# A change to a kernel

A Trainium2 kernel in raw Bass for eight cores. Each change is traced through the code before it is run; then its result is given, and at the end why.

## The inputs

From the reference program:

~~~python
D_MODEL = 1024
BATCH = 8
SEQ = 8192
DEPTH = 2
HEAD_DIM = 64
SWA_Q_HEADS = 8
SWA_KV_HEADS = 2
SWA_WINDOW = 128
FOX_HEADS = 8
BLOCK = 128
D_FF = 2816
CONV_WIDTH = 3
LN_EPS = 1e-5
NEG_INF = -1e30
FOX_GATE_BIAS_INIT = 3.0
DEEPNORM_ALPHA = (2 * DEPTH) ** 0.25
DEEPNORM_BETA = (8 * DEPTH) ** -0.25
SWA_Q = SWA_Q_HEADS * HEAD_DIM
SWA_KV = SWA_KV_HEADS * HEAD_DIM
FOX_W = FOX_HEADS * HEAD_DIM
SPLIT_SIZES = (SWA_Q, SWA_KV, SWA_KV, FOX_W, FOX_W, FOX_W, FOX_HEADS, D_MODEL, D_MODEL)
N_IN = SWA_Q + 2 * SWA_KV + 3 * FOX_W + FOX_HEADS + 2 * D_MODEL
kernel_name = "hybrid_swa_sink_fox_gated_convffn_deepnorm"
def setup_inputs(seed: int = 0) -> dict:
    key = jax.random.key(seed)
    ks = jax.random.split(key, 16)
    f32 = jnp.float32
    L = DEPTH
    beta = DEEPNORM_BETA
    x = jax.random.normal(ks[0], (BATCH, SEQ, D_MODEL), f32)
    ln_mix_g = 1.0 + 0.02 * jax.random.normal(ks[1], (L, D_MODEL), f32)
    ln_mix_b = 0.02 * jax.random.normal(ks[2], (L, D_MODEL), f32)
    col_scale = np.ones((N_IN,), np.float32)
    va0 = SWA_Q + SWA_KV
    col_scale[va0:va0 + SWA_KV] = beta
    vb0 = SWA_Q + 2 * SWA_KV + 2 * FOX_W
    col_scale[vb0:vb0 + FOX_W] = beta
    w_in = jax.random.normal(ks[3], (L, D_MODEL, N_IN), f32) * (D_MODEL ** -0.5) * jnp.asarray(col_scale)
    bias_off = np.zeros((N_IN,), np.float32)
    f0 = SWA_Q + 2 * SWA_KV + 3 * FOX_W
    bias_off[f0:f0 + FOX_HEADS] = FOX_GATE_BIAS_INIT
    b_in = 0.02 * jax.random.normal(ks[4], (L, N_IN), f32) + jnp.asarray(bias_off)
    attn_sinks = 0.5 * jax.random.normal(ks[5], (L, SWA_Q_HEADS), f32)
    w_proj_a = jax.random.normal(ks[6], (L, SWA_Q, D_MODEL), f32) * (SWA_Q ** -0.5) * beta
    w_proj_b = jax.random.normal(ks[7], (L, FOX_W, D_MODEL), f32) * (FOX_W ** -0.5) * beta
    w_out = jax.random.normal(ks[8], (L, D_MODEL, D_MODEL), f32) * (D_MODEL ** -0.5) * beta
    ln_ffn_g = 1.0 + 0.02 * jax.random.normal(ks[9], (L, D_MODEL), f32)
    ln_ffn_b = 0.02 * jax.random.normal(ks[10], (L, D_MODEL), f32)
    w_ffn_in = jax.random.normal(ks[11], (L, D_MODEL, 2 * D_FF), f32) * (D_MODEL ** -0.5) * beta
    conv_w = jax.random.normal(ks[12], (L, CONV_WIDTH, D_FF), f32) * (CONV_WIDTH ** -0.5)
    conv_b = 0.02 * jax.random.normal(ks[13], (L, D_FF), f32)
    w_ffn_out = jax.random.normal(ks[14], (L, D_FF, D_MODEL), f32) * (D_FF ** -0.5) * beta
    return {"x": x, "ln_mix_g": ln_mix_g, "ln_mix_b": ln_mix_b, "w_in": w_in, "b_in": b_in,
            "attn_sinks": attn_sinks, "w_proj_a": w_proj_a, "w_proj_b": w_proj_b, "w_out": w_out,
            "ln_ffn_g": ln_ffn_g, "ln_ffn_b": ln_ffn_b, "w_ffn_in": w_ffn_in, "conv_w": conv_w,
            "conv_b": conv_b, "w_ffn_out": w_ffn_out}
~~~

## The kernel

This version passes the check below. Parts that the changes do not touch are left out, as marked.

~~~python
from collections import deque
from contextlib import ExitStack
import numpy as np
import concourse.bass as bass
import concourse.mybir as mybir
from concourse.bass_utils import run_bass_kernel_spmd
F32 = mybir.dt.float32
BF16 = mybir.dt.bfloat16
AF = mybir.ActivationFunctionType
ALU = mybir.AluOpType
D = 1024
S = 8192
DEPTH = 2
TT = 512
KC = 8
DFF = 2816
FC = DFF // 128
ALPHA = float((2 * DEPTH) ** 0.25)
# ... lines 19 to 28 left out
class Eng:
# ... lines 30 to 33 left out
    def wait(self, *toks):
        for tok in toks:
            if tok is None:
                continue
            if isinstance(tok, list):
                self.wait(*tok)
                continue
            so, v = tok
            if self.waited.get(id(so), 0) >= v:
                continue
            self.waited[id(so)] = v
            self.e.wait_ge(so.sem, v)
    def sig(self, ins):
        self.s.cnt += 1
        ins.then_inc(self.s.sem, 1)
        return (self.s, self.s.cnt)
    def dma(self, out, in_, so, **kw):
        so.cnt += 16
        self.e.dma_start(out=out, in_=in_, **kw).then_inc(so.sem, 16)
        return (so, so.cnt)
# ... lines 54 to 56 left out
        self.free = [None] * len(bufs)
        self.i = 0
    def get(self):
        idx = self.i % len(self.bufs)
        self.i += 1
        return idx, self.bufs[idx], self.free[idx]
def build_program():
    NT = S // TT
    NB = S // 128
    nc = bass.Bass("TRN2", target_bir_lowering=False)
    def din(name, shape, dt=F32):
        return nc.dram_tensor(name, list(shape), dt, kind="ExternalInput").ap()
    def dscr(name, shape, dt):
        return nc.dram_tensor(name, list(shape), dt, kind="Internal").ap()
    xf = din("xf", [NT, 128, KC, TT])
    w1f_in = din("w1f", [DEPTH, 128, 13, KC, 128])
# ... lines 73 to 79 stand in the diff
    b_g = din("b_g", [DEPTH, 128, 16])
    snk = din("snk", [DEPTH, 2, 1, 4])
    ln_in = din("ln", [DEPTH, 128, 4, KC])
    cw_in = din("cw", [DEPTH, 128, 3, FC])
# ... lines 84 to 89 left out
    HB = [dscr(f"HB{l}", [NT, 128, KC, TT], BF16) for l in range(DEPTH)]
    H2 = dscr("H2", [NT, 128, KC, TT], F32)
    W1F = dscr("W1F", [128, 13, KC, 128], BF16)
# ... lines 93 to 99 stand in the diff
    VBP = dscr("VBP", [4, 128, NB, 192], BF16)
    KP = dscr("KP", [8, 3, S], BF16)
    QP = dscr("QP", [8, 3, S], BF16)
    ED = dscr("ED", [8, S], F32)
    OAT = dscr("OAT", [NT, 128, 4, TT], BF16)
    PE = Eng(nc, nc.tensor, "pe")
    ACT = Eng(nc, nc.scalar, "act")
    DVE = Eng(nc, nc.vector, "dve")
    POOL = Eng(nc, nc.gpsimd, "pool")
    SP = Eng(nc, nc.sync, "sp")
# ... lines 110 to 115 left out
    def so(name):
        if name not in sems:
            sems[name] = SemObj(nc, name)
        return sems[name]
# ... lines 120 to 131 left out
    CR = T_("CR", [128, NT + 1, 8], F32)
    t0 = SP.dma(identf[:], c_ident, so("c0"))
# ... lines 134 to 140 stand in the diff
    nc.vector.memset(CR[:, 0, :], 0.0)
    t_const = DVE.sig(nc.vector.memset(tiny[:], 0.0))
    for E in ENGS:
        E.wait(t_const)
    def barrier(extra=()):
        toks = list(extra)
        toks.append(ACT.sig(act(out=tiny[0:1, 0:1], in_=tiny[0:1, 4:5], func=AF.Identity)))
        toks.append(DVE.sig(nc.vector.memset(tiny[0:1, 1:2], 0.0)))
        toks.append(POOL.sig(nc.gpsimd.memset(tiny[0:1, 2:3], 0.0)))
# ... lines 150 to 165 stand in the diff
            w1f = A("w1f", [128, 13, KC, 128], BF16)
            w1v = A("w1v", [128, KC, 648], BF16)
            bq = A("bq", [128, 13], F32)
            bv = A("bv", [128, 648], F32)
            hb = [A(f"hb{i}", [128, KC, TT], BF16) for i in range(2)]
# ... lines 171 to 191 left out
            banks = Ring([es.enter_context(nc.psum_tensor(uniq(f"pa{i}"), [128, 512], F32)) for i in range(2)])
# ... lines 193 to 195 left out
            o1 = es.enter_context(nc.psum_tensor(uniq("pao1"), [128, 512], F32))
# ... lines 197 to 216 stand in the diff
            SP.dma(skt[0:64, :], snk[l, 1].partition_broadcast(64), so_b)
# ... lines 218 to 220 left out
            ld_tok = [None, None]
# ... lines 222 to 234 stand in the diff
                    else:
                        wt[c] = SP.dma(w1v[:], W1V, so("w1b_13"))
# ... lines 237 to 253 left out
            def proj(c, T):
                bi, bank, bfree = banks.get()
                PE.wait(bfree, wt[c], ld_tok[T % 2])
# ... lines 257 to 259 left out
            def stage_a(n, kcur, kprv, qt, t_q):
                b = n % 4
                out = []
                for which in ((0, 1) if n > 0 else (1,)):
# ... lines 264 to 277 left out
                    DVE.wait(t_s, afree)
# ... lines 279 to 281 left out
                    ACT.wait(t_a, pfree)
# ... lines 283 to 286 left out
            def stage_pv(n, parts, t_v):
                PE.wait(t_v, o_free[0], o_free[1])
# ... lines 289 to 295 left out
            def stage_n1(t_o):
                di, dn, dfree = denr.get()
                DVE.wait(t_o, dfree)
# ... lines 299 to 305 left out
                ACT.wait(t_l, rfree)
# ... lines 307 to 309 left out
            def stage_n2(n, ri, rt, t_r, oai, oat, oafree):
                b = n % 4
                qs = slice(b * 128, (b + 1) * 128)
                DVE.wait(t_r, oafree)
# ... lines 314 to 327 left out
            for T in range(NT):
# ... lines 329 to 336 left out
                ACT.wait(t_mm, kfree)
                t_q = ACT.sig(act(out=kt[:], in_=bank[:], func=AF.Identity, bias=bq[:, 4:5], scale=1.0))
                banks.free[bi] = t_q
                for c in range(4):
                    bi, bank, t_mm = proj(c, T)
                    ACT.wait(t_mm, qfree)
# ... lines 343 to 354 left out
                for b in range(4):
                    bi, bank, bfree = banks.get()
                    PE.wait(bfree, wt[13])
# ... lines 358 to 390 left out
                for b in range(4):
                    n = 4 * T + b
                    parts_n = stage_a(n, (kt, vt), kprv, qt, t_q)
                    for c2 in range(2):
# ... lines 395 to 397 left out
                        ACT.wait(t_mm, sbfree)
# ... lines 399 to 415 left out
                        if b == 0 and c2 == 1:
                            bi, bank, bfree = banks.get()
                            PE.wait(bfree, t_lf)
# ... lines 419 to 431 left out
                        if b == 1 and c2 == 1:
                            bi, bank, bfree = banks.get()
                            PE.wait(bfree, t_dt)
                            t_tr = PE.sig(mm(bank[0:32, 0:128], lhsT=dt_[:].rearrange("p b h -> p (b h)"), rhs=identf[:], start=True, stop=True))
                            hi, (kp, qp, r1, r2, ed), hfree = csr.get()
                            DVE.wait(t_tr, hfree)
                            t_1 = DVE.sig(nc.vector.tensor_copy(out=kp[:, 0, :], in_=bank[0:32, 0:128]))
                            DVE.wait(t_1)
# ... lines 440 to 442 left out
                            DVE.wait(t_3)
# ... lines 444 to 448 left out
                            ACT.wait(t_tr, t_2, hfree)
# ... lines 450 to 453 left out
                            for b2 in range(4):
                                ts = slice(T * TT + b2 * 128, T * TT + (b2 + 1) * 128)
                                ps = slice(b2 * 8, (b2 + 1) * 8)
                                SP.dma(KP[:, :, ts], kp[ps], so(f"pash{hi}"))
                                SP.dma(QP[:, :, ts], qp[ps], so(f"pash{hi}"))
                                tk = SP.dma(ED[:, ts], ed[ps], so(f"pash{hi}"))
# ... lines 460 to 465 stand in the diff
                kar.free[(ki + 2) % 3] = t_mm
                var.free[(vi + 2) % 3] = t_mm
            pn, parts, tv, oai_, oat_, oaf_ = pend_pv
            t_o = stage_pv(pn, parts, tv)
            stage_n2(pn, *stage_n1(t_o), oai_, oat_, oaf_)
            barrier(list(stores.values()))
    def phase_b(l):
        hres = xf if l == 0 else H2
        hdst = outT if l == DEPTH - 1 else H2
        with ExitStack() as es:
# ... lines 476 to 478 left out
            hb = A("hb", [128, KC, TT], BF16)
            oab = A("oab", [128, 4, TT], BF16)
            ob = [A(f"ob{i}", [128, 4, TT], BF16) for i in range(2)]
            mg = A("mg", [128, KC, TT], BF16)
            hb1 = A("hb1", [128, KC, TT], BF16)
            actb = A("actb", [128, FC, TT], BF16)
            gbr = Ring([A(f"gb{i}", [128, TT + 2], F32) for i in range(2)])
            tr = Ring([A(f"t{i}", [128, TT], F32) for i in range(3)])
            thr = Ring([A(f"th{i}", [128, TT], F32) for i in range(2)])
            sqr = Ring([A(f"sq{i}", [128, TT], F32) for i in range(2)])
            tmr = Ring([A(f"tm{i}", [128, TT], F32) for i in range(2)])
            acc_r = A("accr", [128, TT], F32)
            acc_q = A("accq", [128, TT], F32)
            mean_s = A("mean", [128, TT], F32)
            var_s = A("vars", [128, TT], F32)
            rstd_s = A("rstd", [128, TT], F32)
            nmr_s = A("nmr", [128, TT], F32)
            hst = Ring([A(f"hst{i}", [128, TT], BF16) for i in range(2)])
            halo = [A(f"halo{i}", [128, FC, 2], F32) for i in range(2)]
            bg = A("bg", [128, 16], F32)
            lnp = A("lnp", [128, 4, KC], F32)
            cwt = A("cwt", [128, 3, FC], F32)
            cbt = A("cbt", [128, FC], F32)
# ... lines 502 to 504 left out
            pr = Ring([A(f"fp{i}", [128, 2, TT], BF16) for i in range(3)])
# ... lines 506 to 511 stand in the diff
            sps = es.enter_context(nc.psum_tensor(uniq("fS"), [128, 2, 2, 512], F32))
            ssl = Ring([sps[:, 0], sps[:, 1]])
            oA = es.enter_context(nc.psum_tensor(uniq("fOA"), [128, 512], F32))
            oB = es.enter_context(nc.psum_tensor(uniq("fOB"), [128, 512], F32))
            banks = Ring([es.enter_context(nc.psum_tensor(uniq(f"pb{i}"), [128, 512], F32)) for i in range(2)])
# ... lines 517 to 525 left out
            t_i = DVE.sig(nc.vector.memset(halo[1][:], 0.0))
            DVE.wait(t_b)
# ... lines 528 to 541 stand in the diff
            wnext = [0]
            wuse = [0]
# ... lines 544 to 550 stand in the diff
                    if any(wbusy[a:a + units]):
                        return
# ... lines 553 to 558 stand in the diff
                    wpos[0] = a + units
                    wnext[0] += 1
            def wget():
                i = wuse[0]
                wuse[0] += 1
                view, tk, a, units = winfo.pop(i)
                return view, tk, (a, units)
            def wdone(span, tok):
                a, units = span
                for u in range(a, a + units):
                    wfree[u] = tok
                    wbusy[u] = False
                wfetch()
# ... lines 572 to 582 left out
            pp_free = [None, None]
# ... lines 584 to 590 stand in the diff
            def load_chunk(i):
# ... lines 592 to 628 left out
            def fox_tile(T):
# ... lines 630 to 645 left out
                Q = qt[T % 2]
                s_out = {}
                def emit_s(ui):
# ... lines 649 to 675 left out
                    ACT.wait(t_s, pfree)
# ... lines 677 to 685 left out
                def emit_pv(ui):
# ... lines 687 to 693 left out
                    if first:
                        PE.wait(o_free[0], o_free[1])
                    PE.wait(t_p)
                    mm(oA[:, c0:TT], lhsT=vch[s][:, jj, 0:128], rhs=pb[:, 0, c0:TT], start=first, stop=fin)
                    t_o = PE.sig(mm(oB[:, c0:TT], lhsT=vch[s][:, jj, 64:192], rhs=pb[:, 1, c0:TT], start=first, stop=fin))
                    pr.free[pi] = t_o
                    if jj == CB - 1 or j == 4 * T + 3:
                        ch_free[s] = t_o
                        load_chunk(ci + 2)
                    if j == 4 * T - 1:
# ... lines 704 to 710 stand in the diff
                        e_free[0] = t_e
                        load_e(i + 1)
# ... lines 713 to 747 stand in the diff
                for ui in range(n + LOOK):
# ... lines 749 to 757 left out
                    yield cost
                while bgq:
                    bgq.popleft()()
# ... lines 761 to 767 stand in the diff
            oa_free = [None]
# ... lines 769 to 773 left out
            hb1_free = [None]
            act_tok = [None]
            act_free = [None]
# ... lines 777 to 786 stand in the diff
                SP.wait(hb_free[0], oa_free[0])
                hb_tok[0] = SP.dma(hb[:], HB[l][T], so("pbhb"))
# ... lines 789 to 794 left out
            def stats_chunk(h, m, t_r):
                qi, sq, qfree = sqr.get()
                ACT.wait(t_r, qfree)
                t_q = ACT.sig(act(out=sq[:], in_=h[:, m, :], func=AF.Square))
                if m == 0:
                    DVE.wait(t_r, acc["pe"])
                    acc["ar"] = DVE.sig(nc.vector.tensor_copy(out=acc_r[:], in_=h[:, 0, :]))
                    POOL.wait(t_q, acc["pe"])
                    acc["aq"] = POOL.sig(nc.gpsimd.tensor_copy(out=acc_q[:], in_=sq[:]))
                else:
                    DVE.wait(t_r, acc["ar"])
                    acc["ar"] = DVE.sig(nc.vector.tensor_tensor(out=acc_r[:], in0=acc_r[:], in1=h[:, m, :], op=ALU.add))
# ... lines 807 to 813 stand in the diff
                b2, k2, f2 = banks.get()
                PE.wait(acc["aq"], f2)
                t_2 = PE.sig(mm(k2[:], lhsT=onesf[:], rhs=acc_q[:], start=True, stop=True))
                acc["pe"] = t_2
                DVE.wait(t_1)
                t_m = DVE.sig(nc.vector.tensor_scalar(out=mean_s[:], in0=k1[:], scalar1=1.0 / D, scalar2=None, op0=ALU.mult))
                banks.free[b1] = t_m
                DVE.wait(t_m)
                t_v = DVE.sig(nc.vector.tensor_tensor(out=var_s[:], in0=mean_s[:], in1=mean_s[:], op=ALU.mult))
                DVE.wait(t_v, t_2)
                t_v = DVE.sig(nc.vector.scalar_tensor_tensor(out=var_s[:], in0=k2[:], scalar=1.0 / D, in1=var_s[:], op0=ALU.mult, op1=ALU.subtract))
                banks.free[b2] = t_v
                ACT.wait(t_v)
                t_l = ACT.sig(act(out=var_s[:], in_=var_s[:], func=AF.Ln, bias=eps_t[:, 0:1], scale=1.0))
                ACT.wait(t_l, rs["dve"])
                t_r = ACT.sig(act(out=rstd_s[:], in_=var_s[:], func=AF.Exp, scale=-0.5))
                def nmr():
# ... lines 831 to 837 stand in the diff
                t_a = DVE.sig(nc.vector.tensor_tensor(out=tb[:], in0=h[:, m, :], in1=rstd_s[:], op=ALU.mult))
                rs["dve"] = t_a
                POOL.wait(t_a)
# ... lines 841 to 871 stand in the diff
                        if l < DEPTH - 1:
                            hi, hs, hfree = hst.get()
                            POOL.wait(t_o, hfree)
                            t_h = POOL.sig(nc.gpsimd.tensor_copy(out=hs[:], in_=h[:, m - 1, :]))
                            SP.wait(t_h)
                            hst.free[hi] = SP.dma(HB[l + 1][T, :, m - 1, :], hs[:], so(f"pbhs{hi}"))
                            stores[("hs", hi)] = hst.free[hi]
                            fr.append(t_h)
                        h_free[T % 2] = fr
# ... lines 881 to 887 stand in the diff
                return ins
            def gp(T):
                O = ob[T % 2]
                for m in range(KC):
                    view, wtok, span = wget()
                    PE.wait(wtok, hb_tok[0], oa_tok[0])
                    pair = []
                    for x in range(2):
# ... lines 896 to 902 stand in the diff
                        ACT.wait(t_g, hfree)
                        t_th = ACT.sig(act(out=th[:], in_=bank[:], func=AF.Tanh, bias=bg[:, 8 * x + m:8 * x + m + 1], scale=0.5))
                        banks.free[bi] = t_th
                        tick()
                        yield 4.0
                        bi, bank, bfree = banks.get()
                        src = oab if x == 0 else O
                        if x == 1 and m == 0:
                            PE.wait(ob_tok[T])
                        PE.wait(bfree)
                        t_y = PE.sig(group(view, 16 + 4 * x, src, 4, bank, 0, 4))
                        ti, tb, tfree = tr.get()
                        DVE.wait(t_y, t_th, tfree)
# ... lines 916 to 919 left out
                        tick()
                        yield 4.0
                    wdone(span, t_y)
# ... lines 923 to 928 stand in the diff
                load_hb(T + 1)
            def dense_iter(T):
                h = hbuf[T % 2]
                for m in range(KC):
                    view, wtok, span = wget()
# ... lines 934 to 940 stand in the diff
                    DVE.wait(t_mm, h_tok[T % 2])
# ... lines 942 to 991 stand in the diff
                    banks.free[bi] = t_ge
                    POOL.wait(gfree)
                    t_hl = POOL.sig(nc.gpsimd.tensor_copy(out=gb[:, 0:2], in_=hin[:, f, :]))
                    ti, tb, tfree = tr.get()
                    POOL.wait(t_ge, tfree)
# ... lines 997 to 1028 stand in the diff
                    wdone(span, t_mm)
                    DVE.wait(t_mm)
                    t_r = DVE.sig(nc.vector.scalar_tensor_tensor(out=h[:, m, :], in0=h[:, m, :], scalar=2.0 * ALPHA, in1=bank[:], op0=ALU.mult, op1=ALU.add))
                    banks.free[bi] = t_r
                    stats_chunk(h, m, t_r)
# ... lines 1034 to 1042 stand in the diff
                la = lb = True
                while la or lb:
# ... lines 1045 to 1059 left out
            for _ in fox_tile(0):
                pass
# ... lines 1062 to 1067 stand in the diff
                    for _ in dense_iter(T):
                        pass
            barrier(list(stores.values()))
# ... lines 1071 to 1090 left out
def host_layout(inputs):
    f = lambda a: np.ascontiguousarray(np.asarray(a, dtype=np.float32))
    w_in, b_in = f(inputs["w_in"]), f(inputs["b_in"])
    L = w_in.shape[0]
# ... lines 1095 to 1101 left out
    w1v = parts(w_in[:, :, vcols]).transpose(0, 2, 1, 3)
    blk = lambda w, nm: parts(w).reshape(L, -1, 128, nm, 128).transpose(0, 3, 2, 1, 4)
# ... lines 1104 to 1110 stand in the diff
        wfo=flat(blk(f(inputs["w_ffn_out"]), KC)),
        b_q=fm(b_in[:, fcols]), b_v=f(b_in[:, vcols].reshape(L, 1, 648)), b_g=fm(b_in[:, O_GA:O_GA + 2048]),
# ... lines 1113 to 1121 left out
    common.update(c_ident=ident, c_negm=negm, c_tri=tri, c_swam=swam)
# ... lines 1123 to 1130 left out
~~~

## The check

Each version is built for the chip and then run in the instruction-level simulator with its race detector on. The run must end, and the outputs must be finite and agree with the reference within bounds. A version can fail by a data race, a semaphore race, a deadlock, NaN or inf, wrong values, a read of memory that it has not written, or a refusal by the build. The simulator fills memory that was never written with NaN and refuses most reads of bytes that still belong to an earlier tile.

## Change 1, to the kernel above

~~~diff
--- before.py
+++ after.py
@@ -73,7 +73,7 @@
     w1v_in = din("w1v", [DEPTH, 128, KC, 648])
     wpost_in = din("wpost", [DEPTH, KC, 128, 24 * 128])
     wo_in = din("wo", [DEPTH, KC, 128, 8 * 128])
-    wf_in = din("wf", [DEPTH, FC, 128, 16 * 128])
+    wf_in = din("wf", [DEPTH, 2 * FC, 128, 8 * 128])
     wfo_in = din("wfo", [DEPTH, KC, 128, FC * 128])
     b_q = din("b_q", [DEPTH, 128, 13])
     b_v = din("b_v", [DEPTH, 1, 648])
@@ -93,7 +93,7 @@
     W1V = dscr("W1V", [128, KC, 648], BF16)
     WPOST = dscr("WPOST", [DEPTH, KC, 128, 24 * 128], BF16)
     WO = dscr("WO", [DEPTH, KC, 128, 8 * 128], BF16)
-    WF = dscr("WF", [DEPTH, FC, 128, 16 * 128], BF16)
+    WF = dscr("WF", [DEPTH, 2 * FC, 128, 8 * 128], BF16)
     WFO = dscr("WFO", [DEPTH, KC, 128, FC * 128], BF16)
     QBP = dscr("QBP", [NT, 128, 4, TT], BF16)
     KBP = dscr("KBP", [4, 128, S], BF16)
@@ -134,7 +134,7 @@
     t3 = SP.dma(trif[:], c_tri, so("c3"))
     t1 = POOL.dma(identb[:], c_ident, so("c1"))
     t2 = POOL.dma(negmb[:], c_negm, so("c2"))
-    xc = [POOL.dma(HB[0][0], xf[0], so("xc0"))]
+    xc = [None]
     DVE.wait(t0, t1, t2, t3)
     nc.vector.memset(onesf[:], 1.0)
     nc.vector.memset(eps_t[:], 4.0 * EPS)
@@ -150,16 +150,25 @@
         for E in ENGS:
             E.wait(*toks)
     cast_tok = {}
-    def cast_post(l):
+    def cast_jobs(l):
+        jobs = []
+        def job(dst, src, key):
+            def run():
+                cast_tok[key] = POOL.dma(dst, src, so(f"wc_{key[0]}{key[1]}"))
+            jobs.append(run)
+        if l > 0:
+            for c in range(13):
+                job(W1F[:, c], w1f_in[l, :, c], ("w1", l))
+            job(W1V, w1v_in[l], ("w1", l))
         for m in range(KC):
-            POOL.dma(WPOST[l, m], wpost_in[l, m], so(f"wc{l}"))
+            job(WPOST[l, m], wpost_in[l, m], ("po", l))
         for m in range(KC):
-            cast_tok[l] = POOL.dma(WO[l, m], wo_in[l, m], so(f"wc{l}"))
-    def cast_ffn(l):
-        for f in range(FC):
-            POOL.dma(WF[l, f], wf_in[l, f], so(f"wc{l}"))
+            job(WO[l, m], wo_in[l, m], ("wo", l))
+        for f in range(0, 2 * FC, 2):
+            job(WF[l, f:f + 2], wf_in[l, f:f + 2], ("wf", l))
         for m in range(KC):
-            cast_tok[l] = POOL.dma(WFO[l, m], wfo_in[l, m], so(f"wc{l}"))
+            job(WFO[l, m], wfo_in[l, m], ("wd", l))
+        return deque(jobs)
     def phase_a(l):
         with ExitStack() as es:
             A = lambda name, shape, dt: es.enter_context(nc.sbuf_tensor(uniq(name), shape, dt))
@@ -197,20 +206,16 @@
             wt = [None] * 14
             worder = [4, 0, 1, 2, 3, 13, 5, 6, 7, 8, 9, 10, 11, 12]
             if l == 0:
+                t_x0 = POOL.dma(hb[0][:], xf[0], so("xc0"))
                 for c in worder:
                     if c < 13:
                         wt[c] = POOL.dma(w1f[:, c], w1f_in[0, :, c], so(f"w1_{c}"))
                     else:
                         wt[c] = POOL.dma(w1v[:], w1v_in[0], so("w1_13"))
-                for T in range(1, NT):
-                    xc.append(POOL.dma(HB[0][T], xf[T], so(f"xc{T % 16}")))
-                cast_post(0)
-                cast_ffn(0)
-                for c in range(13):
-                    POOL.dma(W1F[:, c], w1f_in[1, :, c], so("wc_w1"))
-                cast_tok["w1"] = POOL.dma(W1V, w1v_in[1], so("wc_w1"))
-                cast_post(1)
-                cast_ffn(1)
+                jobs = cast_jobs(0)
+                per = -(-len(jobs) // max(1, NT - 2))
+                for T in (1, 2):
+                    xc.append(POOL.dma(HB[0][T], xf[T], so(f"xc{T % 4}")))
             so_b = so("pab")
             SP.dma(bq[:], b_q[l], so_b)
             SP.dma(mk[:], c_swam, so_b)
@@ -222,13 +227,16 @@
             hb_free = [None, None]
             def load(T):
                 p = T % 2
+                if l == 0 and T == 0:
+                    ld_tok[0] = t_x0
+                    return
                 SP.wait(hb_free[p])
                 if l == 0:
                     SP.wait(xc[T])
                 ld_tok[p] = SP.dma(hb[p][:], HB[l][T], ld_sem[p])
             load(0)
             if l > 0:
-                SP.wait(cast_tok["w1"])
+                SP.wait(cast_tok[("w1", l)])
                 for c in worder:
                     if c < 13:
                         wt[c] = SP.dma(w1f[:, c], W1F[:, c], so(f"w1b_{c}"))
@@ -460,6 +468,15 @@
                             csr.free[hi] = tk
                             stores[("sh", hi)] = tk
                     pend_pv = (n, parts_n, t_v, oai, oat, oafree)
+                if l == 0:
+                    POOL.wait(t_mm)
+                    if T == 0:
+                        POOL.dma(HB[0][0], xf[0], so("xc0"))
+                    if T + 3 < NT:
+                        xc.append(POOL.dma(HB[0][T + 3], xf[T + 3], so(f"xc{(T + 3) % 4}")))
+                    for _ in range(per):
+                        if jobs:
+                            jobs.popleft()()
                 hb_free[p] = t_mm
                 qar.free[qi] = t_mm
                 kprv = (kt, vt)
@@ -506,6 +523,7 @@
             er = [A(f"fe{i}", [128, TT], F32) for i in range(2)]
             ua = [A(f"fu{i}", [128, TT], F32) for i in range(2)]
             rec = A("frec", [128, TT], F32)
+            nu = A("fnu", [128, TT], F32)
             kaug = [A(f"fka{i}", [64, TT], BF16) for i in range(2)]
             qaug = [A(f"fqa{i}", [64, TT], BF16) for i in range(2)]
             btr = [A(f"fbt{i}", [128, NB, 8], F32) for i in range(2)]
@@ -528,14 +546,17 @@
             t_bg = DVE.sig(nc.vector.tensor_scalar(out=bg[:], in0=bg[:], scalar1=0.5, scalar2=None, op0=ALU.mult))
             ACT.wait(t_b, t_bg)
             POOL.wait(t_b, t_i)
-            SP.wait(t_i, cast_tok[l])
-            wseq = [(WPOST[l, m], 3, 24 * 128) for m in range(KC)]
+            SP.wait(t_i)
+            jobs = cast_jobs(l + 1) if l + 1 < DEPTH else deque()
+            per = -(-len(jobs) // max(1, NT - 1))
+            post = [(WPOST[l, m], 3, 24 * 128, "po") for m in range(KC)]
+            wseq = list(post)
             for T in range(NT):
-                wseq += [(WO[l, m], 1, 8 * 128) for m in range(KC)]
+                wseq += [(WO[l, m], 1, 8 * 128, "wo") for m in range(KC)]
                 if T + 1 < NT:
-                    wseq += [(WPOST[l, m], 3, 24 * 128) for m in range(KC)]
-                wseq += [(WF[l, f], 2, 16 * 128) for f in range(FC)]
-                wseq += [(WFO[l, m], 3, FC * 128) for m in range(KC)]
+                    wseq += post
+                wseq += [(WF[l, i], 1, 8 * 128, "wf") for i in range(2 * FC)]
+                wseq += [(WFO[l, m], 3, FC * 128, "wd") for m in range(KC)]
             wfree = [None] * NWU
             wbusy = [False] * NWU
             wpos = [0]
@@ -544,7 +565,7 @@
             winfo = {}
             def wfetch():
                 while wnext[0] < len(wseq):
-                    src, units, cols = wseq[wnext[0]]
+                    src, units, cols, key = wseq[wnext[0]]
                     a = wpos[0]
                     if a + units > NWU:
                         a = 0
@@ -553,6 +574,7 @@
                     for u in range(a, a + units):
                         SP.wait(wfree[u])
                         wbusy[u] = True
+                    SP.wait(cast_tok[(key, l)])
                     view = wring[:, a * WUNIT:a * WUNIT + cols]
                     tk = SP.dma(view, src, so(f"wr{wnext[0] % 16}"))
                     winfo[wnext[0]] = (view.rearrange("p (c n) -> p c n", n=128), tk, a, units)
@@ -584,7 +606,7 @@
             ob_tok = {}
             ob_free = [None, None]
             o_free = [None, None]
-            u_free = [None, None]
+            u_free = [None]
             rec_free = [None]
             bt_free = [None, None]
             bgq = deque()
@@ -704,7 +726,7 @@
                         while bgq:
                             bgq.popleft()()
                         i = 4 * T + p
-                        DVE.wait(t_o, u_free[0], u_free[1], e_tok[i])
+                        DVE.wait(t_o, u_free[0], e_tok[i])
                         nc.vector.tensor_tensor(out=ua[0][:], in0=oA[:], in1=er[0][:], op=ALU.mult)
                         t_e = DVE.sig(nc.vector.tensor_tensor(out=ua[1][:], in0=oB[:], in1=er[1][:], op=ALU.mult))
                         o_free[0] = o_free[1] = t_e
@@ -713,35 +735,34 @@
                     if j == 4 * T + 3:
                         while bgq:
                             bgq.popleft()()
-                        DVE.wait(t_o, u_free[0], u_free[1])
+                        DVE.wait(t_o, u_free[0], o_free[0], rec_free[0])
                         if T == 0:
-                            nc.vector.tensor_copy(out=ua[0][:], in_=oA[:])
-                            t_u = DVE.sig(nc.vector.tensor_copy(out=ua[1][:], in_=oB[:]))
+                            nc.vector.tensor_copy(out=nu[0:64, :], in_=oA[0:64, :])
+                            nc.vector.tensor_copy(out=rec[0:64, :], in_=oA[64:128, :])
+                            nc.vector.tensor_copy(out=nu[64:128, :], in_=oB[64:128, :])
+                            t_u = DVE.sig(nc.vector.tensor_copy(out=rec[64:128, :], in_=oB[0:64, :]))
                         else:
-                            DVE.wait(o_free[0])
-                            nc.vector.tensor_tensor(out=ua[0][:], in0=oA[:], in1=ua[0][:], op=ALU.add)
-                            t_u = DVE.sig(nc.vector.tensor_tensor(out=ua[1][:], in0=oB[:], in1=ua[1][:], op=ALU.add))
+                            nc.vector.tensor_tensor(out=nu[0:64, :], in0=oA[0:64, :], in1=ua[0][0:64, :], op=ALU.add)
+                            nc.vector.tensor_tensor(out=rec[0:64, :], in0=oA[64:128, :], in1=ua[0][64:128, :], op=ALU.add)
+                            nc.vector.tensor_tensor(out=nu[64:128, :], in0=oB[64:128, :], in1=ua[1][64:128, :], op=ALU.add)
+                            t_u = DVE.sig(nc.vector.tensor_tensor(out=rec[64:128, :], in0=oB[0:64, :], in1=ua[1][0:64, :], op=ALU.add))
+                            u_free[0] = t_u
                         o_free[0] = o_free[1] = t_u
                         norm(T, p, t_u)
                 def norm(T, p, t_u):
-                    st_ = {}
-                    def recip(x, q):
-                        cs = slice(q * 256, (q + 1) * 256)
-                        DVE.wait(t_u, rec_free[0])
-                        lo, hi = (64, 0) if x == 0 else (0, 64)
-                        st_[x] = DVE.sig(nc.vector.reciprocal(out=rec[hi:hi + 64, cs], in_=ua[x][lo:lo + 64, cs]))
-                    def fin_(x):
-                        hi = 0 if x == 0 else 64
-                        DVE.wait(st_[x], ob_free[T % 2])
-                        tk = DVE.sig(nc.vector.tensor_tensor(out=ob[T % 2][hi:hi + 64, p, :], in0=ua[x][hi:hi + 64, :], in1=rec[hi:hi + 64, :], op=ALU.mult))
-                        u_free[x] = tk
-                        if x == 1:
-                            rec_free[0] = tk
-                            ob_tok[T] = tk
-                    for x in range(2):
-                        for q in range(2):
-                            bgq.append(lambda x=x, q=q: recip(x, q))
-                        bgq.append(lambda x=x: fin_(x))
+                    st_ = [None]
+                    def recip(q):
+                        cs = slice(q * 128, (q + 1) * 128)
+                        DVE.wait(t_u)
+                        st_[0] = DVE.sig(nc.vector.reciprocal(out=rec[:, cs], in_=rec[:, cs]))
+                    def fin_():
+                        DVE.wait(st_[0], ob_free[T % 2])
+                        tk = DVE.sig(nc.vector.tensor_tensor(out=ob[T % 2][:, p, :], in0=nu[:], in1=rec[:], op=ALU.mult))
+                        rec_free[0] = tk
+                        ob_tok[T] = tk
+                    for q in range(4):
+                        bgq.append(lambda q=q: recip(q))
+                    bgq.append(fin_)
                 if T == 1:
                     load_e(4)
                 n = len(units)
@@ -761,7 +782,7 @@
                     yield 0.0
             def fox_cost(T):
                 return 4 * (4 * T * 3.0 + 4 * 4.0)
-            lnq = deque()
+            ln1q, ln2q = deque(), deque()
             hb_tok = [None]
             hb_free = [None]
             oa_tok = [None]
@@ -777,10 +798,11 @@
             acc = {"ar": None, "aq": None, "pe": None}
             rs = {"dve": None, "pool": None}
             stores = {}
-            def tick(n=1):
-                for _ in range(n):
-                    if lnq:
-                        lnq.popleft()()
+            def tick():
+                if ln1q:
+                    ln1q.popleft()()
+                elif ln2q:
+                    ln2q.popleft()()
             def load_hb(T):
                 if T >= NT:
                     return
@@ -807,7 +829,7 @@
                     POOL.wait(t_q, acc["aq"])
                     acc["aq"] = POOL.sig(nc.gpsimd.tensor_tensor(out=acc_q[:], in0=acc_q[:], in1=sq[:], op=ALU.add))
                 sqr.free[qi] = acc["aq"]
-            def ln_stats():
+            def ln_stats(q):
                 b1, k1, f1 = banks.get()
                 PE.wait(acc["ar"], f1)
                 t_1 = PE.sig(mm(k1[:], lhsT=onesf[:], rhs=acc_r[:], start=True, stop=True))
@@ -831,7 +853,7 @@
                     DVE.wait(t_r, rs["pool"])
                     rs["t"] = DVE.sig(nc.vector.scalar_tensor_tensor(out=nmr_s[:], in0=mean_s[:], scalar=-1.0, in1=rstd_s[:], op0=ALU.mult, op1=ALU.mult))
                     POOL.wait(rs["t"])
-                lnq.append(nmr)
+                q.append(nmr)
             def ln_pre(h, m, pst):
                 ti, tb, tfree = tmr.get()
                 DVE.wait(rs["t"], tfree)
@@ -841,31 +863,36 @@
                 t_t = POOL.sig(nc.gpsimd.tensor_tensor(out=tb[:], in0=tb[:], in1=nmr_s[:], op=ALU.add))
                 rs["pool"] = t_t
                 pst[m] = (ti, tb, t_t)
-            def ln_post(h, m, pst, gi):
+            def ln_post(h, m, pst, gi, T):
                 ti, tb, t_t = pst[m]
+                if T < NT // 2:
+                    ACT.wait(t_t)
+                    t_o = ACT.sig(act(out=h[:, m, :], in_=tb[:], func=AF.Identity, scale=lnp[:, gi, m:m + 1], bias=lnp[:, gi + 1, m:m + 1]))
+                    tmr.free[ti] = t_o
+                    return t_o
                 DVE.wait(t_t)
                 t_o = DVE.sig(nc.vector.tensor_scalar(out=h[:, m, :], in0=tb[:], scalar1=lnp[:, gi, m:m + 1], scalar2=lnp[:, gi + 1, m:m + 1],
                                                       op0=ALU.mult, op1=ALU.add))
                 tmr.free[ti] = t_o
                 return t_o
-            def queue_ln1(h):
+            def queue_ln1(h, T):
                 pst = {}
                 def step(m):
                     if m < KC:
                         ln_pre(h, m, pst)
                     if m > 0:
-                        t_o = ln_post(h, m - 1, pst, 0)
+                        t_o = ln_post(h, m - 1, pst, 0, T)
                         POOL.wait(t_o, hb1_free[0])
                         hb1_tok[0] = POOL.sig(nc.gpsimd.tensor_copy(out=hb1[:, m - 1, :], in_=h[:, m - 1, :]))
                 for m in range(KC + 1):
-                    lnq.append(lambda m=m: step(m))
+                    ln1q.append(lambda m=m: step(m))
             def queue_ln2(h, T):
                 pst = {}
                 def step(m):
                     if m < KC:
                         ln_pre(h, m, pst)
                     if m > 0:
-                        t_o = ln_post(h, m - 1, pst, 2)
+                        t_o = ln_post(h, m - 1, pst, 2, T)
                         SP.wait(t_o)
                         stores[("h", T % 2)] = tk = SP.dma(hdst[T, :, m - 1, :], h[:, m - 1, :], so(f"pbst{T % 2}"))
                         fr = [tk]
@@ -881,7 +908,7 @@
                         if m == KC:
                             load_h(T + 2)
                 for m in range(KC + 1):
-                    lnq.append(lambda m=m: step(m))
+                    ln2q.append(lambda m=m: step(m))
             def group(view, rows, rhs, n, bank, lo, hi):
                 for k in range(lo, hi):
                     ins = mm(bank[:], lhsT=view[:, rows + k, :], rhs=rhs[:, k, :], start=(k == 0), stop=(k == n - 1))
@@ -896,7 +923,6 @@
                         bi, bank, bfree = banks.get()
                         PE.wait(bfree)
                         group(view, 8 * x, hb, 8, bank, 0, 4)
-                        tick()
                         yield 4.0
                         t_g = PE.sig(group(view, 8 * x, hb, 8, bank, 4, 8))
                         hi, th, hfree = thr.get()
@@ -923,6 +949,10 @@
                     POOL.wait(t_m, mg_free[0])
                     mg_tok[0] = POOL.sig(nc.gpsimd.tensor_tensor(out=mg[:, m, :], in0=pair[0][1][:], in1=pair[1][1][:], op=ALU.add))
                     tr.free[pair[0][0]] = tr.free[pair[1][0]] = mg_tok[0]
+                    if m == 1 or m == 5:
+                        for _ in range(per // 2 + 1):
+                            if jobs:
+                                jobs.popleft()()
                 hb_free[0] = t_y
                 oa_free[0] = t_y
                 ob_free[T % 2] = t_y
@@ -934,7 +964,6 @@
                     bi, bank, bfree = banks.get()
                     PE.wait(wtok, bfree, mg_tok[0])
                     group(view, 0, mg, 8, bank, 0, 4)
-                    tick()
                     yield 4.0
                     t_mm = PE.sig(group(view, 0, mg, 8, bank, 4, 8))
                     wdone(span, t_mm)
@@ -942,50 +971,33 @@
                     t_r = DVE.sig(nc.vector.scalar_tensor_tensor(out=h[:, m, :], in0=h[:, m, :], scalar=2.0 * ALPHA, in1=bank[:], op0=ALU.mult, op1=ALU.add))
                     banks.free[bi] = t_r
                     if m == 0 and T > 0:
-                        ln_stats()
+                        ln_stats(ln2q)
                         queue_ln2(hbuf[(T - 1) % 2], T - 1)
                     stats_chunk(h, m, t_r)
-                    tick()
                     yield 4.0
                 mg_free[0] = t_mm
-                while lnq:
-                    tick()
                 if T + 1 < NT:
+                    if T > 0:
+                        ln2q.popleft()()
                     g = gp(T + 1)
                     for _ in range(2):
                         yield next(g)
-                    ln_stats()
-                    queue_ln1(h)
+                    ln_stats(ln1q)
+                    queue_ln1(h, T)
                     for c in g:
                         yield c
                 else:
-                    ln_stats()
-                    queue_ln1(h)
-                while lnq:
+                    while ln2q:
+                        tick()
+                    ln_stats(ln1q)
+                    queue_ln1(h, T)
+                while ln1q or ln2q:
                     tick()
                 hin, hout = halo[T % 2], halo[(T + 1) % 2]
                 PE.wait(hb1_tok[0])
-                pend = [None]
-                def fin_():
-                    if pend[0] is None:
-                        return
-                    f, ti, tb, hi, th, t_th, bu, banku, t_u = pend[0]
-                    pend[0] = None
-                    DVE.wait(t_th)
-                    t_s = DVE.sig(nc.vector.scalar_tensor_tensor(out=tb[:], in0=th[:], scalar=1.0, in1=tb[:], op0=ALU.add, op1=ALU.mult))
-                    thr.free[hi] = t_s
-                    DVE.wait(t_s, t_u, act_free[0])
-                    act_tok[0] = DVE.sig(nc.vector.tensor_tensor(out=actb[:, f, :], in0=tb[:], in1=banku[:], op=ALU.mult))
-                    banks.free[bu] = act_tok[0]
-                    tr.free[ti] = act_tok[0]
-                for f in range(FC):
-                    view, wtok, span = wget()
-                    bi, bank, bfree = banks.get()
-                    PE.wait(wtok, bfree)
-                    group(view, 0, hb1, 8, bank, 0, 4)
-                    fin_()
-                    yield 4.0
-                    t_g = PE.sig(group(view, 0, hb1, 8, bank, 4, 8))
+                fs = {}
+                t_act = [None] * FC
+                def gate_out(f, bi, bank, t_g):
                     gi, gb, gfree = gbr.get()
                     ACT.wait(t_g, gfree)
                     t_ge = ACT.sig(act(out=gb[:, 2:TT + 2], in_=bank[:], func=AF.Identity))
@@ -997,32 +1009,71 @@
                     t_1 = POOL.sig(nc.gpsimd.tensor_scalar(out=tb[:], in0=gb[:, 2:TT + 2], scalar1=cwt[:, 2, f:f + 1], scalar2=cbt[:, f:f + 1],
                                                            op0=ALU.mult, op1=ALU.add))
                     t_ho = POOL.sig(nc.gpsimd.tensor_copy(out=hout[:, f, :], in_=gb[:, TT:TT + 2]))
-                    yield 4.0
-                    bu, banku, bfree = banks.get()
-                    PE.wait(bfree)
-                    group(view, 8, hb1, 8, banku, 0, 4)
-                    DVE.wait(t_1, t_hl, t_ge)
+                    fs[f] = dict(gi=gi, gb=gb, ti=ti, tb=tb, tap=[t_ge, t_hl, t_1], ho=t_ho)
+                def taps(f):
+                    z = fs[f]
+                    gb, tb = z["gb"], z["tb"]
+                    DVE.wait(z["tap"])
                     t_2 = DVE.sig(nc.vector.scalar_tensor_tensor(out=tb[:], in0=gb[:, 1:TT + 1], scalar=cwt[:, 1, f:f + 1], in1=tb[:], op0=ALU.mult, op1=ALU.add))
                     DVE.wait(t_2)
-                    t_3 = DVE.sig(nc.vector.scalar_tensor_tensor(out=tb[:], in0=gb[:, 0:TT], scalar=cwt[:, 0, f:f + 1], in1=tb[:], op0=ALU.mult, op1=ALU.add))
-                    gbr.free[gi] = [t_3, t_ho]
-                    yield 4.0
-                    t_u = PE.sig(group(view, 8, hb1, 8, banku, 4, 8))
-                    wdone(span, t_u)
+                    z["conv"] = DVE.sig(nc.vector.scalar_tensor_tensor(out=tb[:], in0=gb[:, 0:TT], scalar=cwt[:, 0, f:f + 1], in1=tb[:], op0=ALU.mult, op1=ALU.add))
+                    gbr.free[z["gi"]] = [z["conv"], z["ho"]]
+                def tanh_(f):
+                    z = fs[f]
                     hi, th, hfree = thr.get()
-                    ACT.wait(t_3, hfree)
-                    t_th = ACT.sig(act(out=th[:], in_=tb[:], func=AF.Tanh, scale=0.5))
-                    pend[0] = (f, ti, tb, hi, th, t_th, bu, banku, t_u)
-                    yield 4.0
+                    ACT.wait(z["conv"], hfree)
+                    z["hi"], z["th"] = hi, th
+                    z["tanh"] = ACT.sig(act(out=th[:], in_=z["tb"][:], func=AF.Tanh, scale=0.5))
+                def silu_(f):
+                    z = fs[f]
+                    DVE.wait(z["tanh"])
+                    z["silu"] = DVE.sig(nc.vector.scalar_tensor_tensor(out=z["tb"][:], in0=z["th"][:], scalar=1.0, in1=z["tb"][:], op0=ALU.add, op1=ALU.mult))
+                    thr.free[z["hi"]] = z["silu"]
+                def fin_(f):
+                    z = fs.pop(f)
+                    DVE.wait(z["silu"], z["t_u"], act_free[0])
+                    t_act[f] = DVE.sig(nc.vector.tensor_tensor(out=actb[:, f, :], in0=z["tb"][:], in1=z["banku"][:], op=ALU.mult))
+                    banks.free[z["bu"]] = t_act[f]
+                    tr.free[z["ti"]] = t_act[f]
+                for i in range(FC + 3):
+                    if i < FC:
+                        view, wtok, span = wget()
+                        bi, bank, bfree = banks.get()
+                        PE.wait(wtok, bfree)
+                        group(view, 0, hb1, 8, bank, 0, 4)
+                    if i >= 3:
+                        fin_(i - 3)
+                    if 1 <= i <= FC:
+                        taps(i - 1)
+                    if i < FC:
+                        yield 4.0
+                        t_g = PE.sig(group(view, 0, hb1, 8, bank, 4, 8))
+                        wdone(span, t_g)
+                        gate_out(i, bi, bank, t_g)
+                        yield 4.0
+                    if 2 <= i < FC + 2:
+                        z = fs[i - 2]
+                        view, wtok, span = wget()
+                        z["bu"], z["banku"], bfree = banks.get()
+                        PE.wait(wtok, bfree)
+                        group(view, 0, hb1, 8, z["banku"], 0, 4)
+                        silu_(i - 2)
+                        yield 4.0
+                        z["t_u"] = t_u = PE.sig(group(view, 0, hb1, 8, z["banku"], 4, 8))
+                        wdone(span, t_u)
+                    if 1 <= i <= FC:
+                        tanh_(i - 1)
+                    if 2 <= i < FC + 2:
+                        yield 4.0
                 hb1_free[0] = t_u
-                POOL.wait(t_ho)
-                fin_()
                 for m in range(KC):
                     view, wtok, span = wget()
                     bi, bank, bfree = banks.get()
-                    PE.wait(wtok, bfree, act_tok[0])
+                    PE.wait(wtok, bfree)
                     for lo in range(0, FC, 4):
-                        ins = group(view, 0, actb, FC, bank, lo, min(FC, lo + 4))
+                        hi = min(FC, lo + 4)
+                        PE.wait(t_act[hi - 1])
+                        ins = group(view, 0, actb, FC, bank, lo, hi)
                         if lo + 4 < FC:
                             yield 4.0
                     t_mm = PE.sig(ins)
@@ -1034,9 +1085,9 @@
                     yield 2.0
                 act_free[0] = t_mm
                 if T == NT - 1:
-                    ln_stats()
+                    ln_stats(ln2q)
                     queue_ln2(h, T)
-                    while lnq:
+                    while ln2q:
                         tick()
             def merge(ga, ca, gb_, cb):
                 a = b = 0.0
@@ -1062,6 +1113,9 @@
             wfetch()
             merge(fox_tile(1), fox_cost(1), gp(0), 192.0)
             for T in range(NT):
+                if T == NT - 1:
+                    while jobs:
+                        jobs.popleft()()
                 if T + 2 < NT:
                     merge(fox_tile(T + 2), fox_cost(T + 2), dense_iter(T), 784.0)
                 else:
@@ -1104,7 +1158,9 @@
     wa = f(inputs["w_proj_a"])[:, qa_cols, :]
     wpost = np.concatenate([blk(w_in[:, :, O_GA:O_GA + D], KC), blk(w_in[:, :, O_GB:O_GB + D], KC), blk(wa, KC), blk(f(inputs["w_proj_b"]), KC)], axis=3)
     wffn = f(inputs["w_ffn_in"])
-    wf = np.concatenate([blk(wffn[:, :, :DFF], FC), blk(wffn[:, :, DFF:], FC)], axis=3)
+    wg, wu = blk(wffn[:, :, :DFF], FC), blk(wffn[:, :, DFF:], FC)
+    order = [w for i in range(FC + 2) for w in ([wg[:, i]] if i < FC else []) + ([wu[:, i - 2]] if i >= 2 else [])]
+    wf = np.stack(order, axis=1)
     flat = lambda w: np.ascontiguousarray(w.reshape(w.shape[0], w.shape[1], 128, -1))
     return dict(
         w1f=f(w1f), w1v=f(w1v), wpost=flat(wpost), wo=flat(blk(f(inputs["w_out"]), KC)), wf=flat(wf),
~~~

### Trace

**Step 1, the hunks.**
- `wf_in` and `WF` become `2 * FC` blocks of `8 * 128` columns.
- `xc = [None]`; the casts become `cast_jobs` with one semaphore per key and layer.
- Phase A: tile 0 is loaded straight into `hb[0]`; `HB[0][T]` and the jobs are issued tile by tile.
- Fox: a new SBUF `nu`; `norm` works over 128 partitions in `nu`/`rec`; `u_free` has one entry.
- `wseq` gains keys; `wfetch` waits for `cast_tok`.
- `lnq` splits into `ln1q` and `ln2q`; three `tick()` sites go; `ln_post` uses ACT while `T < NT // 2`.
- Wo stage: draining of LN2 is changed.
- The FFN becomes a skewed pipeline over `tr`, `gbr`, `thr`, `banks`.
- The host reorders `wf`.

**Step 2, casts of x.** Is `HB[0][0]` written before phase B reads it, since its token is dropped? `xc0` counts 16 (`t_x0`), 32 (`HB[0][0]`), 48 (`HB[0][4]`). `load(4)` makes SP wait for 48, which needs all three. The next increment, for tile 8, is issued after the `t_mm` of T=5, hence after tile 4 was loaded. Closed by `SP.wait(xc[T])`.

**Step 3, cast jobs.** Layer 0 has 8+8+22+8 = 46 jobs, and `per` = ceil(46/14) = 4, so 16 tiles issue all. Layer 1 has 60; `per` = 4, six per `gp`, and the rest goes at T=15 by `while jobs`. Each key's last token is the sum of all its increments, so a wait for it means all landed. `W1F` is read only in layer 1 after `cast_tok[("w1", l)]`.

**Step 4, fox normalisation.** `nu[0:64]` takes `oA[0:64]`, `rec[0:64]` takes `oA[64:128]`; the B half is mirrored. The old code divided the same rows. Each add has one PSUM input and one SBUF input, so the one-PSUM-input limit holds. `DVE.wait(..., rec_free[0])` covers reuse, and `bgq` is drained before. The four reciprocals cover 4×128 = 512 columns. This part holds.

**Step 5, weight order.** The host emits g0, g1, g2, u0, g3, u1, ..., g21, u19, u20, u21: 44 blocks. The loop calls `wget` for the gate at `i < FC` and for up `i-2` at `2 <= i < FC + 2`, the same sequence. Each is one unit of 1024 columns.

**Step 6, FFN rings.** With g0 on bank 0: g1 bank 1, g2 bank 0, u0 bank 1. At i=3, g3 takes bank 0, then `fin_(0)` frees bank 1 before u1 asks. At i=22, u20 takes bank 0 (free: `t_ge` of g21); at i=23, u21 takes bank 1, freed by `fin_(19)`. `tr` has three slots: at i=3 `fin_(0)` precedes `gate_out(3)`. `gbr` is released by `taps(i-1)` before `gate_out(i)`. The `thr` slot wanted by `tanh_(i-1)` was released by `silu_(i-3)`. The removed `POOL.wait(t_ho)` is replaced through `gbr.free`, which ACT waits on before the `t_ge` that POOL waits on. `actb` is guarded by `PE.wait(t_act[hi - 1])`.

**Step 7, ACT writing h.** Does the DVE residual read `h[:, m, :]` after ACT's write? POOL waits for `t_o`, PE waits for `hb1_tok[0]`, and DVE waits for `t_mm`. Ordered.

**Step 8, when does LN2 of T-1 run?** Take T=1. At m=0, `ln_stats(ln2q)` and `queue_ln2(hbuf[0], 0)` put ten entries in `ln2q`: `nmr` and step(0) to step(8). Both ticks of the wo loop are gone, and so is `while lnq: tick()`. After the loop `ln2q.popleft()()` runs only `nmr`. The first `next(g)` reaches the first yield of `gp` without a tick. The second passes one `tick()`, which runs LN2 step(0), because `ln1q` is empty. Then comes `ln_stats(ln1q)`.

**Step 9, are the statistics separate?** `mean_s`, `rstd_s` and `nmr_s` are each allocated once. `ln_stats(ln1q)` writes `rstd_s` after `ACT.wait(t_l, rs["dve"])`, which waits only for readers already emitted, here LN2 chunk 0. LN1's `nmr` then rewrites `nmr_s`. `tick` serves `ln1q` first, so LN2 step(1) to step(7) call `ln_pre` afterwards and multiply tile 0 by tile 1's LN1 statistics. Nothing in the queues saves the old values. Seven of eight chunks are normalised with another tile's numbers.

**Step 10, the pending `tmr` slot.** `tmr` has two slots. LN2 step(0) takes one, call it s, and its `ln_post` comes only in step(1). LN1's eight `ln_pre` calls take 1-s, s, 1-s, ..., s. At the second, `tfree` is the older release of s, so nothing protects LN2's value. The write is ordered by `DVE.wait(rs["t"])`, because `nmr` waited for `rs["pool"]`, but the contents are lost. LN2 step(1) takes 1-s and then posts chunk 0 from s, which holds LN1's chunk 7 of tile T. `HB[1]`, `H2` and later `outT` get it in channels 0 to 127. This occurs for every T from 1 to 14, in both layers.

**Step 11, is that misread also unordered?** For T below 8 LN1's post 7 ran on ACT and waited for its `t_t`, so the following ACT read is ordered. At T=8, LN1 posts on DVE while LN2 of tile 7 posts on ACT. LN1's chunk 7 comes at the tenth tick and LN2 step(1) at the twelfth. In between, `gp`'s printed ACT waits are `t_g` and an older `hfree`; the post waits only for its old `t_t`. No printed edge links POOL's last write of s to this read. The fox lines in between are left out, so a link there cannot be excluded. A race report is therefore possible too.

**Step 12, the last tile.** At T=15 the `else` branch drains `ln2q` before `ln_stats(ln1q)`, which confirms that the shared buffers need that order. Only T from 1 to 14 are hit.

**Step 13, weighing.** Slots, banks, casts and weights hold. The overlap of LN2 with LN1's statistics (step 9) and the overwritten pending chunk (step 10) follow on every schedule, and all values stay finite. Replacing 128 channels by another tile's data is far beyond rounding. The T=8 ordering gap could be reported sooner, but it depends partly on unseen lines. The forecast is wrong values, with a data race as the alternative.

Verdict before the run: it gives wrong values (chance of passing: 3 in 100).

### Result

The version failed with a data race.

~~~text
RaceCondition: Single-core race (core 0)
READ(tm0_78) without proper synchronization with prior op WRITE(tm0_78) which is Pool instruction #1134, but this READ is only synchronized with Pool instructions through #1122.
Prior Instruction I-33524 :  PL TensorTensor out=[dt.float32@tm0_78_set:[[512, 128], [1, 512]]] in=[dt.float32@tm0_78_set:[[512, 128], [1, 512]], dt.float32@nmr_85_set:[[512, 128], [1, 512]]] op=AluOpType.add  update:S[s_pool]++1
Current Instruction I-33574 : ACT Activation out=[dt.float32@h1_61_set:[[4096, 128], [1, 512]]] in=[dt.float32@tm0_78_set:[[512, 128], [1, 512]], dt.float32@lnp_91_set+24:[[32, 128], [1, 1]], dt.float32@lnp_91_set+16:[[32, 128], [1, 1]], 0] func=ActivationFunctionType.Identity  update:S[s_act]++1
~~~

## Trying a fix

Steps 9 to 11 found it. The Pool add #1134 is LN1's last write of `tm0_78`; the ACT read into `h1_61`, with `lnp_91_set+16` and `+24`, is LN2's post of chunk 0, synchronised only through #1122. LN2 must finish before `ln_stats(ln1q)`.

~~~diff
--- before.py
+++ after.py
@@ -983,4 +983,6 @@
                     for _ in range(2):
                         yield next(g)
+                    while ln2q:
+                        tick()
                     ln_stats(ln1q)
                     queue_ln1(h, T)
~~~

At that point `ln1q` is empty, so the ticks run LN2 steps 1 to 8 with their own `rstd_s` and `nmr_s`, and each `tmr` slot is posted before it is taken again. The drain takes no bank and needs no later PE work, so it adds no deadlock, nor any SBUF space. The risk is a second fault that the first one hid, in the skewed FFN, the last tiles or layer 1; the trace found none there. Chance of passing: 86 in 100.

The patched version passed the check.

The pass confirms that draining LN2 first cures the fault; the patched version was not run on a chip. It gives up LN2's spread over the rest of `gp(T + 1)`: steps 1 to 8 are now emitted together. "LN2 must finish before `ln_stats(ln1q)`" holds only while both share `tmr` or the statistics; draining before `g = gp(T + 1)` is another place. No run tested the other hunks alone.

## Why change 1 failed

The deciding rule comes from the code and the message: a ring slot must not be taken again before its pending reader is issued. A chip would be harmed. The chunk is overwritten under any timing, and the Trainium skill's architecture overview calls unsynchronized access by independent engines a real hazard.

Before the change, `while lnq: tick()` drained the single queue before LN1's `ln_stats()`.

The trace in hindsight. Step 11 found this pair and even T=8. Step 13 then ranked it below wrong values because it "depends partly on unseen lines". It granted that the gap "could be reported sooner", but gave too little weight to this: the race detector stops the run in mid-flight, while values are compared only at the end.

The printed `gp` could settle more. With two ticks per half, and counted as in step 11, the eleventh follows a tanh and the twelfth follows the product. LN1 step(8), with DVE's wait for chunk 7, runs at the eleventh. That half's tanh is already issued by then, so its waits cannot carry the order. Only left-out lines, above all the fox lines, were open before the run. The message answers for them: the ACT read is synchronised only through #1122, so they carry no such order either.

Step 3 is wrong that "the rest goes at T=15". Six jobs per `gp` over `gp(0)` to `gp(9)` make 60, so none remain.

The wrong statistics of step 9 and the lost chunk of step 10 follow from the code, but their values were not run to a comparison. The patched version has neither, because LN2's queue is empty before LN1's statistics are written.

To carry over. When one work queue is split into two that share a small buffer ring, check that no queue takes a slot, or rewrites a shared buffer, whose reader is still pending in the other. If the readers sit on different engines and no other wait links them, a race report can come before any value comparison.
